# A change to a kernel

A Trainium2 kernel in raw Bass. Each change is traced through the code before it is run; then its result is given, and at the end why.

## The inputs

From the reference program:

~~~python
D_MODEL = 1024
BATCH = 1
SEQ = 256
DEPTH = 2
RET_HEADS = 4
RET_DK = 128
RET_DV = 256
RET_QK = RET_HEADS * RET_DK
RET_V = RET_HEADS * RET_DV
RET_CHUNK = 128
ROPE_BASE = 10000.0
SB_HEADS = 8
SB_DH = 64
SB_W = SB_HEADS * SB_DH
SB_BLOCK = 128
FF = ((8 * D_MODEL + 3 * 256 - 1) // (3 * 256)) * 256
NORM_EPS = 1e-6
IN_SPLITS = (RET_QK, RET_QK, RET_V, RET_V, SB_W, SB_W, SB_W, D_MODEL, D_MODEL)
IN_COLS = sum(IN_SPLITS)
HEAD_DIM = 64
MLA_HEADS = 8
MLA_Q_RANK = 256
MLA_KV_RANK = 128
MLA_NOPE = 64
MLA_ROPE = 32
MLA_V = 64
DSA_HEADS = 4
IDX_HEADS = 8
IDX_DIM = 32
DSA_TOPK_MAX = 256
DIL_CONFIGS = ((128, 1), (512, 4), (2048, 16))
DIL_HEADS = 4
MIX_WIDTH = (MLA_HEADS + DSA_HEADS + DIL_HEADS) * HEAD_DIM
ROPE_THETA = 500000.0
ROT_HEAD_DIMS = HEAD_DIM // 4
ROT_IDX_DIMS = IDX_DIM // 4
Q_BLOCK = 128
N_GROUPS = 4
EXPERTS_PER_GROUP = 8
TOP_K_IN_GROUP = 2
EXPERT_HIDDEN = 256
DEEPNORM_ALPHA = (2.0 * DEPTH) ** 0.25
DEEPNORM_BETA = (8.0 * DEPTH) ** -0.25
def setup_inputs(seed=0):
    out = dict(first_inputs(seed))
    for name, value in second_inputs(seed + 1).items():
        if name != "x":
            out[name + "_2"] = value
    return out
def setup_inputs(seed=0):
    import zlib
    import numpy as np
    out = dict(_drawn_inputs(seed))
    spreads = {}
    factors = {'mla_q_norm_2': 8.0,
     'mla_kv_norm_2': 7.293,
     'router_group_b_2': 7.055,
     'router_expert_b_2': 6.209}
    for name, (base, spread) in spreads.items():
        noise = np.random.default_rng([zlib.crc32(name.encode()), seed]).standard_normal(out[name].shape)
        drawn = base * np.exp(spread * noise) if base else spread * noise
        out[name] = __import__('jax').numpy.asarray(drawn.astype(out[name].dtype))
    for name, factor in factors.items():
        out[name] = (out[name] * factor).astype(out[name].dtype)
    return out
~~~

## The kernel

This version passes the check below. Parts that the changes do not touch are left out, as marked.

~~~python
from contextlib import ExitStack
import concourse.bass as bass
import numpy as np
from concourse import mybir
F32 = mybir.dt.float32
F32R = mybir.dt.float32r
BF16 = mybir.dt.bfloat16
I32 = mybir.dt.int32
U32 = mybir.dt.uint32
ALU = mybir.AluOpType
ACT = mybir.ActivationFunctionType
AX_X = mybir.AxisListType.X
P = 128
LAYERS = 2
SEQ = 256
TT = SEQ // P
D = 1024
KT = D // P
BANKS = 8
RING = 6
HIGH = 3
EXPERT_SLOTS = 12
KINDS = ("gate", "up", "down")
UNIT = 2048
EPS = 1e-6
# ... lines 26 to 28 left out
FF = 2816
PAIRS = FF // (2 * P)
# ... lines 31 to 34 left out
TRI = SEQ + P
HM, NOPE, ROPE, VM = 8, 64, 32, 64
QR, KVR = 256, 128
HD = 64
HI, DI = 8, 32
HX = 4
# ... lines 41 to 61 left out
    def __init__(self, seq, after=None):
        self.start = {} if after is None else {r: after.end(r) for r in set(after.start) | set(after.per)}
        self.per, self.place = {}, {}
        for key, r in seq:
# ... lines 66 to 71 left out
    def before(self, key, layer, more=0):
# ... lines 73 to 78 left out
    def __init__(self, sem, per, start=0):
        self.sem, self.per, self.start = sem, per, start
    def at(self, layer, k):
        return layer * self.per + (self.start + k)
# ... lines 83 to 143 left out
    order = ["C", "A", "B", "q0", "q1", "uq", "ukv", "k0", "k1", "v0", "v1"]
# ... lines 145 to 155 left out
    half = DK // 2
# ... lines 157 to 163 left out
        for j0, i0, n, at in ((0, 0, SEQ, 0), (P, P, P, SEQ)):
# ... lines 165 to 168 left out
    for _, half in ROT.values():
# ... lines 170 to 187 left out
def build(nc, src, out, debug=None):
    banks = mixer_banks()
    units = mixer_units()
# ... lines 191 to 193 left out
    with ctx:
        def sb(name, shape, dt=F32):
            return ctx.enter_context(nc.sbuf_tensor(name, shape, dt))
        def sem(name):
            return ctx.enter_context(nc.semaphore(name))
        def signal(name, per, start=0):
            return Signal(sem(name), per, start)
# ... lines 201 to 209 left out
        def split(view, of_twins=None):
            for name, first, n, of in of_twins or twins:
                reach = sum((count - 1) * step for step, count in [list(d) for d in view.ap][1:])
                if name == view.tensor.name and first <= view.offset and view.offset + reach < first + n:
                    return bass.AP(of, view.offset - first, [[n, P]] + [list(d) for d in view.ap][1:])
            assert view.tensor.dtype == F32R
            return view
        ring, at = sb_split("ring", [P, RING, UNIT])
        twin(ring, at, 0, RING * UNIT)
        ident = sb("ident", [P, P])
        suffix = sb("suffix", [P, P])
        ones = sb("ones", [P, P])
        minus_half = sb("minus_half", [P, 4])
        lstat = sb("lstat", [P, 3, 4])
        H = sb("H", [P, TT, D])
        xn, at = sb_split("xn", [P, TT, D])
        twin(xn, at, 0, TT * D)
        T8, at = sb_split("T8", [P, KT, SEQ])
        twin(T8, at, 0, KT * SEQ)
        T8low = xn.rearrange("p t (k n) -> p (t k) n", n=SEQ)
        high, at = sb_split("high", [P, HIGH, UNIT])
        twin(high, at, 0, HIGH * UNIT)
        gains = sb("gains", [P, 2, KT])
        stat = sb("stat", [P, 8])
# ... lines 234 to 265 left out
        gfinal = carve(D)
# ... lines 267 to 280 left out
        rg = carve(TT, D)
        gr = carve(TT, D)
        gs = carve(TT, D)
# ... lines 284 to 294 left out
        guT = retT[:, 4:8, :]
        guTlow = retTlow[:, 0:4, :]
# ... lines 297 to 302 left out
        before = carve(P)
# ... lines 304 to 381 left out
        filled = [sem(f"filled{b}") for b in range(BANKS)]
        landed = [sem(f"landed{s}") for s in range(EXPERT_SLOTS)]
        unit_read = signal("unit_read", len(CHUNKS) + 3 + 1 + 3 + 2 * PAIRS - 1)
        high_done = signal("high_done", len(units.place))
        low_done = signal("low_done", len(units.place))
# ... lines 387 to 403 stand in the diff
        rotated = signal("rotated", 4)
# ... lines 405 to 429 left out
        ret_gated = signal("ret_gated", 2)
        rT_act = signal("rT_act", 4)
# ... lines 432 to 438 stand in the diff
        gu_mul = signal("gu_mul", 2 * PAIRS)
        gu_high = signal("gu_high", 2 * PAIRS)
        gu_done = signal("gu_done", 2 * PAIRS)
# ... lines 442 to 446 left out
        x_ready = signal("x_ready", 4, TT)
# ... lines 448 to 519 left out
        def bank_of(key):
            return ps[:, banks[key], :]
# ... lines 522 to 524 left out
        for kp in range(4):
# ... lines 526 to 549 left out
        for kp in range(4):
# ... lines 551 to 559 left out
        for by, signal_ in ((BY_ACT, u_act), ([c for c, _, _ in CHUNKS2 if c not in BY_ACT], u_dve)):
# ... lines 561 to 583 left out
        order = list(units.place)
# ... lines 585 to 590 left out
        units_per_step = order.index(("gate", 4)) - order.index(("gate", 2))
        def released(key, l, step=0):
            if key in said_at:
                return unit_read.sem, unit_read.at(l, said_at[key]) + step * said_per_step
            name, u = key
            fill = {"up": ("gu", 2 * u + 1), "down": ("ffn", 3), "w_ret_o": ("ret", 3), "w_sb_o": ("sb", 3),
                    "w_out": ("wo", 3)}.get(name, (name, 1))
            return filled[banks[fill]], banks.before(fill, l) + 1 + step
# ... lines 599 to 605 left out
        def released2(key, l):
            name = key[0]
            if name in KINDS:
                fill = ("gu", 0, key[2]) if name != "down" else ("yg", 0, key[2], 1)
                return filled[banks2[fill]], in_pass(fill, l, key[1]) + 1
            if key in said2_at:
                return unit_read2.sem, unit_read2.at(l, said2_at[key])
            fill = {"uq": ("uq", 3), "ukv": ("ukv", 3), "w_o_2": ("wo", 3)}.get(name, (name, 1))
# ... lines 614 to 624 stand in the diff
            nc.vector.wait_ge(high_done.sem, high_done.at(l, n + 1) + step * units_per_step)
            slot = ring[:, units[order[n]], :]
            nc.vector.tensor_tensor(split(slot), slot, split(high[:, n % HIGH, :]),
                                    ALU.subtract).then_inc(low_done.sem, 1)
        def high_part2(n, l):
            key = split2[n]
            nc.scalar.wait_ge(landed[units2[key]], (units2.before(key, l) + 1) * 16)
            if n >= HIGH:
                nc.scalar.wait_ge(*released2(split2[n - HIGH], l))
            nc.scalar.activation(split(high[:, n % HIGH, 0:used(key)]), ring[:, units2[key], 0:used(key)],
                                 ACT.Copy).then_inc(high2_done.sem, 1)
        def low_part2(n, l):
            nc.vector.wait_ge(high2_done.sem, high2_done.at(l, n + 1))
            slot = ring[:, units2[split2[n]], 0:used(split2[n])]
            nc.vector.tensor_tensor(split(slot), slot, split(high[:, n % HIGH, 0:used(split2[n])]),
                                    ALU.subtract).then_inc(low2_done.sem, 1)
        def product3(acc, stationary, moving, start, stop, of=split):
            (sh, sl), (mh, ml) = [tuple(of(a) for a in pair) for pair in (stationary, moving)]
            nc.tensor.matmul(acc, sh, mh, start=start, stop=False)
            nc.tensor.matmul(acc, sh, ml, start=False, stop=False)
            return nc.tensor.matmul(acc, sl, mh, start=False, stop=stop)
# ... lines 646 to 656 left out
        def _(sp_):
            col = dict(CHUNKS)
            def source(key, l):
# ... lines 660 to 663 left out
                if name in ("gate", "up"):
                    w = src["w_gate_up"].rearrange("l (p k) n -> (l p) k n", k=KT)
                    first = (name == "up") * FF
# ... lines 667 to 677 left out
            def wait_released(key, l):
                sp_.wait_ge(*released(key, l))
            def on_all(row):
                return row.rearrange("(a d) -> a d", a=1).to_broadcast([P, row.shape[0]])
            table_small = [(freq[:, 0, :], src["c_freq"]), (freq[:, 1, :], src["c_sign"]),
# ... lines 683 to 689 stand in the diff
                    sp_.wait_ge(nT_dve.sem, nT_dve.at(l, 0))
# ... lines 691 to 698 stand in the diff
                    if l == 0 and n == RING:
                        for to, of in table_small:
                            sp_.dma_start(to, of, allow_slow_non_contiguous=True).then_inc(first_in, 16)
                    slot = units[key]
                    if n >= RING:
                        wait_released(order[n - RING], l)
# ... lines 705 to 707 left out
                    sp_.dma_start(into(key), source(key, l)).then_inc(landed[slot], 16)
# ... lines 709 to 738 left out
            def into2(key, width=None):
                name = key[0]
                if name in KINDS:
                    slot = expert_slots(name, key[2], key[3])
                    slot = slot if name == "down" else slot[:, KINDS.index(name), :]
                else:
                    slot = ring[:, units2[key], :]
# ... lines 746 to 755 left out
            for l in range(LAYERS):
                for n, key in enumerate(dense):
                    slot = units2[key]
# ... lines 759 to 811 left out
            sp_.wait_ge(x_ready.sem, x_ready.at(LAYERS, 0))
            sp_.dma_start(out.rearrange("b (t p) d -> (b p) t d", p=P), H[:]).then_inc(out_done, 16)
            sp_.wait_ge(out_done, 16)
        @block.tensor
        def _(pe):
            def claim(key, l, more=0):
                old = held_before(banks, key)
                if old is not None:
# ... lines 820 to 828 stand in the diff
                return T8[:, k, cols], T8low[:, k, cols]
            def keep_running(acc, n):
                for _ in range(n):
                    nc.tensor.matmul(acc, ones[:].bitcast(BF16)[:, 0:P],
                                     ones[:].bitcast(BF16).unsqueeze(1).to_broadcast([P, 2, 2 * P]),
# ... lines 834 to 843 stand in the diff
                                          start=(u == 0 and k == 0), stop=(u == 1 and k == 3))
                        if u == 1:
                            mm.then_inc(filled[banks[(c, t)]], 1)
                    if u == 0:
                        mm.then_inc(unit_read.sem, 1)
            def project_turned(c, l):
                for u in range(2):
                    w = weights((c, u), l)
                    for b in range(2):
                        acc = claim((c, b), l) if u == 0 else bank_of((c, b))
                        for j in range(2):
                            cols = slice((2 * b + j) * P, (2 * b + j + 1) * P)
# ... lines 856 to 858 left out
                        if u == 1:
                            mm.then_inc(filled[banks[(c, b)]], 1)
                    if u == 0:
                        mm.then_inc(unit_read.sem, 1)
            def turn(key, a, b, l):
                acc = claim(key, l)
                for j, block_ in enumerate((a, b)):
                    for t in range(TT):
# ... lines 867 to 875 stand in the diff
                    turn((name, b), lambda t: qk[:, which, t, 2 * b * P:(2 * b + 1) * P],
                         lambda t: qk[:, which, t, (2 * b + 1) * P:(2 * b + 2) * P], l)
            def triangle(key, kt_, qt_, l):
                acc = claim(key, l)
                nc.tensor.matmul(acc[:, 0:SEQ], kt_[:, 0:P], qt_, start=True, stop=True)
                nc.tensor.matmul(acc[:, SEQ:TRI], kt_[:, P:SEQ], qt_[:, P:SEQ], start=True,
                                 stop=True).then_inc(filled[banks[key]], 1)
# ... lines 883 to 900 left out
            def retention_out(h, l):
# ... lines 902 to 906 left out
                nc.tensor.matmul(acc[:, DV:2 * DV], ST[:, h, SEQ:TRI], v[1], start=False,
                                 stop=True).then_inc(filled[banks[("ro", h)]], 1)
            def output_product(name, w_name, aT, n_units, l, ready, per_unit):
# ... lines 910 to 926 stand in the diff
                for name, at in (("gate", 0), ("up", SEQ)):
                    w = weights((name, p), l, step)
                    for j in range(2):
                        key = ("gu", 2 * p + j)
                        acc = claim(key, l, step * 4) if name == "gate" else bank_of(key)
                        for k in range(KT):
                            if first and name == "gate" and j == 0:
                                pe.wait_ge(nT_dve.sem, nT_dve.at(l, 8 + k + 1))
                            mm = product3(acc[:, at:at + SEQ], [a[:, k, j * P:(j + 1) * P] for a in w], X(k),
                                          start=(k == 0), stop=(k == KT - 1))
                        if name == "up":
                            mm.then_inc(filled[banks[key]], 1)
                    if name == "gate":
# ... lines 940 to 965 stand in the diff
                project_turned("sk", l)
# ... lines 967 to 995 left out
                for kp in range(4):
                    turn(("rT", kp), lambda t: retn[:, t, 2 * kp * P:(2 * kp + 1) * P],
# ... lines 998 to 1010 stand in the diff
                down(0, l, 0, begin=True)
                with pe.Fori(0, (PAIRS - 3) // 2) as it:
# ... lines 1013 to 1150 left out
            for l in range(LAYERS):
# ... lines 1152 to 1244 left out
                def moe_pass(pass_):
# ... lines 1246 to 1326 left out
                    first = pass_ == 0
# ... lines 1328 to 1375 left out
        def _(act):
            def content(key, l, more=0):
# ... lines 1378 to 1389 stand in the diff
                                             scale=gains[:, w, 2 * kp + j:2 * kp + j + 1]).then_inc(nT_act.sem, 1)
            def leave(key, l, to, signal_, scale=1.0):
                nc.scalar.activation(to, content(key, l), ACT.Copy, scale=scale).then_inc(signal_.sem, 1)
            def leave_high(key, l, to, signal_):
                nc.scalar.activation(split(to), content(key, l)[:, 0:to.shape[1]],
# ... lines 1395 to 1410 stand in the diff
                        leave((name, b), l, flat(to[:, 2 * b:2 * b + 2, :]), sqk_in, scale)
                    high_parts(*{"sq": (8, 9), "sk": (10, 11)}[name])
# ... lines 1413 to 1470 left out
                for t in range(TT):
                    nc.scalar.activation(gs[:, t, :], gs[:, t, :], ACT.Sigmoid).then_inc(gates.sem, 1)
                high_parts(29, 33)
                for kp in range(4):
# ... lines 1475 to 1482 stand in the diff
                        if i >= 4:
                            act.wait_ge(gu_mul.sem, gu_mul.at(l, i - 3) + step * 4)
                        nc.scalar.activation(silu_g[:, i % 4, :], acc[:, 0:SEQ], ACT.Silu).then_inc(g_silu.sem, 1)
                first = order.index(("gate", 2))
# ... lines 1487 to 1490 left out
                with act.Fori(0, (PAIRS - 3) // 2) as it:
                    for p in (2, 3):
                        for n in range(3):
                            high_part(first + 1 + 3 * (p - 2) + n, l, it)
# ... lines 1495 to 1500 stand in the diff
                return bank2(key)
            def leave2(key, l, to, signal_, rows=P, width=512, scale=1.0, at=0):
                acc = content2(key, l)[0:rows, at:at + width]
                nc.scalar.activation(to, acc, ACT.Copy, scale=scale).then_inc(signal_.sem, 1)
# ... lines 1505 to 1511 left out
            for l in range(LAYERS):
# ... lines 1513 to 1522 left out
                for n, (lo, hi) in enumerate(((0, 256), (256, 384))):
                    for t in range(TT):
                        nc.scalar.activation(relu[:, t, lo:hi], U[:, t, lo:hi], ACT.Square,
                                             accum_out=lstat[:, 0, 2 * n + t:2 * n + t + 1]).then_inc(latent_sq.sem, 1)
# ... lines 1527 to 1620 left out
                def more_passes(done):
                    with act.If(passes <= done):
                        skip_pass(PASSES - done)
                    with act.Else():
                        moe_pass(done)
                        if done + 1 < PASSES:
                            more_passes(done + 1)
                more_passes(1)
        @block.vector
        def _(dve):
# ... lines 1631 to 1647 stand in the diff
                        if j == 0:
                            dve.wait_ge(nT_act.sem, nT_act.at(l, 8 * w + k + 2))
                        nc.vector.scalar_tensor_tensor(out=split(T8low[:, k, :]),
                                                       in0=acc[:, j * SEQ:(j + 1) * SEQ],
                                                       scalar=gains[:, w, k:k + 1], in1=split(T8[:, k, :]), op0=ALU.mult,
                                                       op1=ALU.subtract).then_inc(nT_dve.sem, 1)
# ... lines 1654 to 1672 left out
                                        ALU.mult).then_inc(rotated.sem, 1)
            def flat(a):
# ... lines 1675 to 1683 stand in the diff
                c1 = 6.28125
                c2 = float(np.float32(np.round((two_pi - c1) * 2 ** 20) / 2 ** 20))
# ... lines 1686 to 1705 left out
            def signs():
                dve.wait_ge(table_done, 3)
                for t in range(TT):
                    nc.vector.tensor_tensor(rotation[1][:, t, :], rotation[1][:, t, :], freq[:, 1, :],
                                            ALU.mult).then_inc(table_step, 1)
                dve.wait_ge(table_step, N_ANGLES + TT)
            for l in range(LAYERS):
                def low_parts(first, last):
# ... lines 1714 to 1721 stand in the diff
                for which, name in enumerate(("rq", "rk")):
                    low_parts(*((3, 3), (4, 5))[which])
# ... lines 1724 to 1735 left out
                for h in range(HS + 1):
# ... lines 1737 to 1741 left out
                    if h >= 1:
                        g = h - 1
                        dve.wait_ge(ln_done.sem, ln_done.at(l, g + 1))
                        nc.vector.scalar_tensor_tensor(out=sp[:, g, :], in0=z[:, g, :], scalar=0.0,
                                                       in1=lnt[:, g % 2, :], op0=ALU.max,
                                                       op1=ALU.add).then_inc(sp_done.sem, 1)
                    if h == 3:
                        low_part(14, l)
                    if h == 6:
# ... lines 1751 to 1756 stand in the diff
                    if h < HR:
                        acc = content(("ro", h), l)
# ... lines 1759 to 1802 left out
                for i in range(4):
                    t, cols = i // 2, slice(i % 2 * 512, (i % 2 + 1) * 512)
                    nc.vector.tensor_tensor(xn[:, t, cols], content(("ret", i), l), gr[:, t, cols],
                                            ALU.mult).then_inc(ret_out.sem, 1)
                low_parts(32, 33)
                for i in range(4):
# ... lines 1809 to 1835 stand in the diff
                            dve.wait_ge(gu_done.sem, gu_done.at(l, i - 3) + step * 4)
                        dve.wait_ge(g_silu.sem, g_silu.at(l, i + 1) + step * 4)
                        nc.vector.tensor_tensor(gu_full[:, i % 4, :], bank_of(("gu", i))[:, SEQ:2 * SEQ],
                                                silu_g[:, i % 4, :], ALU.mult).then_inc(gu_mul.sem, 1)
                first = order.index(("gate", 2))
# ... lines 1841 to 1844 left out
                with dve.Fori(0, (PAIRS - 3) // 2) as it:
                    for p in (2, 3):
                        for n in range(3):
                            low_part(first + 1 + 3 * (p - 2) + n, l, it)
# ... lines 1849 to 1860 stand in the diff
            def leave2(key, l, to, signal_, rows=P, width=512):
# ... lines 1862 to 1875 left out
            for l in range(LAYERS):
# ... lines 1877 to 1926 left out
                for h in range(HI):
# ... lines 1928 to 1930 left out
                    for t, (lo, hi) in enumerate(((0, P), (P, TRI))):
# ... lines 1932 to 1934 left out
                        else:
                            last = nc.vector.scalar_tensor_tensor(out=score[:, lo:hi], in0=relu[:, h % 2, lo:hi],
# ... lines 1937 to 2074 left out
                for t in range(TT):
                    last = nc.vector.scalar_tensor_tensor(
# ... lines 2077 to 2087 left out
                def make_picks(four, pass_):
                    dve.wait_ge(rank_ready.sem, rank_ready.at(l, 1) + pass_)
                    for t in range(TT):
                        last = nc.vector.scalar_tensor_tensor(
# ... lines 2092 to 2114 left out
                def moe_pass(pass_):
# ... lines 2116 to 2145 left out
                    for d in range(DUOS):
# ... lines 2147 to 2158 left out
                        for half in range(2):
                            cols = slice(half * 512, (half + 1) * 512)
# ... lines 2161 to 2167 left out
                    for i in range(4):
                        t, cols = i // 2, slice(i % 2 * 512, (i % 2 + 1) * 512)
# ... lines 2170 to 2187 left out
                def more_passes(done):
# ... lines 2189 to 2191 left out
                    with dve.Else():
                        moe_pass(done)
                        if done + 1 < PASSES:
                            more_passes(done + 1)
                        else:
                            second_norm(PASSES)
                more_passes(1)
# ... lines 2199 to 2206 stand in the diff
                nc.gpsimd.affine_select(out=blocks, in_=blocks, pattern=[[0, 2], [1, P]], compare_op=ALU.is_gt,
                                        fill=0.0, base=0, channel_multiplier=-1).then_inc(signal_.sem, 1)
            pool.wait_ge(const_set, 1)
            inverse_rms(0, 0)
            for l in range(LAYERS):
# ... lines 2212 to 2219 left out
                for h in range(HR):
                    wait_apart(pool, head_var.sem, head_var.at(l, h + 1))
                    nc.gpsimd.tensor_scalar(rstd[:, h, :], mv[:, h, :, 1], EPS, None, ALU.add).then_inc(pool_step, 1)
                    pool.wait_ge(pool_step, h + 1)
                    nc.gpsimd.tensor_tensor(rstd[:, h, :], rstd[:, h, :], minus_half[:, 0:2],
                                            ALU.pow).then_inc(head_rstd.sem, 1)
                for h in range(HS):
                    causal(h, w_exp, w_masked, l)
                for i in (0, 2):
                    t, cols = i // 2, slice(i % 2 * 512, (i % 2 + 1) * 512)
# ... lines 2230 to 2236 stand in the diff
                        pool.wait_ge(unit_read.sem, unit_read.at(l, said_at["down", (i - 4) // 2])
                                     + step * said_per_step)
                    wait_apart(pool, gu_mul.sem, gu_mul.at(l, i + 1) + step * 4)
                    nc.gpsimd.tensor_copy(split(guT[:, i % 4, :]), gu_full[:, i % 4, :]).then_inc(gu_high.sem, 1)
                    pool.wait_ge(gu_high.sem, gu_high.at(l, i + 1) + step * 4)
                    nc.gpsimd.tensor_tensor(split(guTlow[:, i % 4, :]), gu_full[:, i % 4, :], split(guT[:, i % 4, :]),
                                            ALU.subtract).then_inc(gu_done.sem, 1)
# ... lines 2244 to 2308 left out
    src = {name: nc.dram_tensor(f"in_{name}", a.shape, mybir.dt.from_np(a.dtype), kind="ExternalInput").ap()
           for name, a in arrays.items()}
# ... lines 2311 to 2314 left out
~~~

## The check

Each version is built for the chip and then run in the instruction-level simulator with its race detector on. The run must end, and the outputs must be finite and agree with the reference within bounds. A version can fail by a data race, a semaphore race, a deadlock, NaN or inf, wrong values, a read of memory that it has not written, or a refusal by the build. The simulator fills memory that was never written with NaN and refuses most reads of bytes that still belong to an earlier tile.

## Change 1, to the kernel above

~~~diff
--- before.py
+++ after.py
@@ -387,17 +387,19 @@
         first_in = sem("first_in")
         ident_in = sem("ident_in")
         const_in = sem("const_in")
-        x_in = sem("x_in")
+        x_in = [sem(f"x_in{t}") for t in range(TT)]
+        first_high = sem("first_high")
+        first_low = sem("first_low")
         out_done = sem("out_done")
         const_set = sem("const_set")
         dve_step = sem("dve_step")
         act_step = sem("act_step")
         pool_step = sem("pool_step")
-        h_added = signal("h_added", 8, 3)
-        sumsq = signal("sumsq", 4)
+        h_added = signal("h_added", 8, 4)
+        sumsq = signal("sumsq", 8)
         gains_in = signal("gains_in", 32)
-        meansq = signal("meansq", 2)
-        rms = signal("rms", 2)
+        meansq = signal("meansq", 4)
+        rms = signal("rms", 4)
         xn_done = signal("xn_done", 4)
         nT_act = signal("nT_act", 16)
         nT_dve = signal("nT_dve", 16)
@@ -432,7 +434,8 @@
         rT_dve = signal("rT_dve", 4)
         ret_out = signal("ret_out", 4)
         sb_gated = signal("sb_gated", 4)
-        merged = signal("merged", 4)
+        merged = signal("merged", 2)
+        merged_pool = signal("merged_pool", 2)
         mT_act = signal("mT_act", 4)
         mT_dve = signal("mT_dve", 4)
         g_silu = signal("g_silu", 2 * PAIRS)
@@ -614,11 +617,25 @@
             return filled[banks2[fill]], banks2.before(fill, l) + 1
         def used(key):
             return 4 * COL2[key[0]][1] if key[0] in COL2 else UNIT
+        def first_high_part():
+            nc.scalar.wait_ge(landed[units[order[0]]], 16)
+            for n, done in enumerate((first_high, high_done.sem)):
+                cols = slice(n * UNIT // 2, (n + 1) * UNIT // 2)
+                nc.scalar.activation(split(high[:, 0, cols]), ring[:, units[order[0]], cols],
+                                     ACT.Copy).then_inc(done, 1)
+        def first_low_part():
+            for n, (ready, done) in enumerate(((first_high, first_low), (high_done.sem, low_done.sem))):
+                cols = slice(n * UNIT // 2, (n + 1) * UNIT // 2)
+                nc.vector.wait_ge(ready, 1)
+                slot = ring[:, units[order[0]], cols]
+                nc.vector.tensor_tensor(split(slot), slot, split(high[:, 0, cols]), ALU.subtract).then_inc(done, 1)
         def high_part(n, l, step=0):
             key = order[n]
             nc.scalar.wait_ge(landed[units[key]], (units.before(key, l) + 1 + step) * 16)
             if n >= HIGH:
                 nc.scalar.wait_ge(*released(order[n - HIGH], l, step))
+            elif l > 0:
+                nc.scalar.wait_ge(*released(order[n - HIGH], l - 1))
             nc.scalar.activation(split(high[:, n % HIGH, :]), ring[:, units[key], :],
                                  ACT.Copy).then_inc(high_done.sem, 1)
         def low_part(n, l, step=0):
@@ -683,7 +700,10 @@
                            (pos_i[:], src["positions_2"].rearrange("b (t p) -> p (b t)", p=P))]
             small = [(rope1, src["c_rope"]), (decay, src["c_decay"]), (suffix[:], src["c_suffix"]),
                      (gfinal, on_all(src["norm_final"]))]
-            sp_.dma_start(H[:], src["x"].rearrange("b (t p) d -> (b p) t d", p=P)).then_inc(x_in, 16)
+            for t in range(TT):
+                sp_.dma_start(H[:, t, :], src["x"].rearrange("b (t p) d -> (b p) t d", p=P)[:, t, :]).then_inc(x_in[t], 16)
+                if t == 0:
+                    sp_.dma_start(ident[:], src["c_ident"]).then_inc(ident_in, 16)
             for l in range(LAYERS):
                 if l > 0:
                     sp_.wait_ge(nT_act.sem, nT_act.at(l, 0))
@@ -691,8 +711,6 @@
                 for w, g in enumerate(("norm_mix", "norm_ffn")):
                     sp_.dma_start(gains[:, w, :], src[g][l].rearrange("(p k) -> p k", k=KT)).then_inc(gains_in.sem, 16)
                 for n, key in enumerate(order):
-                    if l == 0 and n == 1:
-                        sp_.dma_start(ident[:], src["c_ident"]).then_inc(ident_in, 16)
                     if l == 0 and n == 3:
                         for to, of in small:
                             sp_.dma_start(to, of, allow_slow_non_contiguous=True).then_inc(const_in, 16)
@@ -820,9 +838,12 @@
                     signal_, k = bank_read[old]
                     pe.wait_ge(signal_.sem, signal_.at(l, k) + more)
                 return bank_of(key)
-            def weights(key, l, step=0):
+            def weights(key, l, step=0, in_halves=False):
                 n = order.index(key)
-                pe.wait_ge(low_done.sem, low_done.at(l, n + 1) + step * units_per_step)
+                if in_halves:
+                    pe.wait_ge(first_low, 1)
+                else:
+                    pe.wait_ge(low_done.sem, low_done.at(l, n + 1) + step * units_per_step)
                 k = 8 if key[0] in ("gate", "up") else 4 if key[0] in dict(CHUNKS) else 2
                 return [a.rearrange("p (k n) -> p k n", k=k) for a in (high[:, n % HIGH, :], ring[:, units[key], :])]
             def X(k, cols=slice(None)):
@@ -834,10 +855,13 @@
                                      start=True, stop=True)
             def project(c, l, piece=None):
                 for u in range(2):
-                    w = weights((c, u), l)
+                    in_halves = piece is not None and l == 0 and u == 0
+                    w = weights((c, u), l, in_halves=in_halves)
                     for t in range(TT):
                         acc = claim((c, t), l) if u == 0 else bank_of((c, t))
                         for k in range(4):
+                            if in_halves and t == 0 and k == 2:
+                                pe.wait_ge(low_done.sem, 1)
                             if piece is not None and t == 0:
                                 pe.wait_ge(nT_dve.sem, nT_dve.at(l, piece + 4 * u + k + 1))
                             mm = product3(acc, X(4 * u + k, slice(t * P, (t + 1) * P)), [a[:, k, :] for a in w],
@@ -867,9 +891,14 @@
                         mm = nc.tensor.transpose(acc[:, j * SEQ + t * P:j * SEQ + (t + 1) * P], block_(t), ident[:])
                 mm.then_inc(filled[banks[key]], 1)
             def turn_norm(name, l, k0):
-                pe.wait_ge(xn_done.sem, xn_done.at(l, k0 + 2))
-                for kp in range(4):
-                    turn((name, kp), lambda t: xn[:, t, 2 * kp::8], lambda t: xn[:, t, 2 * kp + 1::8], l)
+                for t in range(TT):
+                    pe.wait_ge(xn_done.sem, xn_done.at(l, k0 + t + 1))
+                    for k in range(KT):
+                        acc = claim((name, k // 2), l) if t == 0 and k % 2 == 0 else bank_of((name, k // 2))
+                        mm = nc.tensor.transpose(acc[:, k % 2 * SEQ + t * P:k % 2 * SEQ + (t + 1) * P],
+                                                 xn[:, t, k::8], ident[:])
+                        if t == TT - 1 and k % 2 == 1:
+                            mm.then_inc(filled[banks[(name, k // 2)]], 1)
             def turn_heads(name, which, l):
                 pe.wait_ge(roped.sem, roped.at(l, 2 * which + 2))
                 for b in range(2):
@@ -910,17 +939,18 @@
                 for u in range(n_units):
                     w = weights((w_name, u), l)
                     pe.wait_ge(ready.sem, ready.at(l, per_unit * (u + 1)))
-                    for j in range(2):
-                        for i in range(4):
-                            t, half = divmod(i, 2)
-                            if u == 0 and j == 0:
-                                claim((name, i), l)
-                            last = u == n_units - 1 and j == 1
-                            mm = product3(bank_of((name, i)), [a[:, 2 * u + j, t * P:(t + 1) * P] for a in aT],
-                                          [a[:, j, half * 512:(half + 1) * 512] for a in w],
-                                          start=(u == 0 and j == 0), stop=last)
-                            if last:
-                                mm.then_inc(filled[banks[(name, i)]], 1)
+                    by_j = [(j, i) for j in range(2) for i in range(4)]
+                    by_bank = [(j, i) for i in range(4) for j in range(2)]
+                    for j, i in by_bank if u == n_units - 1 else by_j:
+                        t, half = divmod(i, 2)
+                        if u == 0 and j == 0:
+                            claim((name, i), l)
+                        last = u == n_units - 1 and j == 1
+                        mm = product3(bank_of((name, i)), [a[:, 2 * u + j, t * P:(t + 1) * P] for a in aT],
+                                      [a[:, j, half * 512:(half + 1) * 512] for a in w],
+                                      start=(u == 0 and j == 0), stop=last)
+                        if last:
+                            mm.then_inc(filled[banks[(name, i)]], 1)
                     if u < n_units - 1:
                         mm.then_inc(unit_read.sem, 1)
             def gate_up(p, l, step, first=False):
@@ -940,26 +970,32 @@
                         mm.then_inc(unit_read.sem, 1)
             def down(p, l, step, begin=False, end=False):
                 w = weights(("down", p), l, step)
-                for j in range(2):
+                by_j = [(j, i) for j in range(2) for i in range(4)]
+                by_bank = [(j, i) for i in range(4) for j in range(2)]
+                for j, i in by_bank if end else by_j:
                     tile = 2 * p + j
-                    pe.wait_ge(gu_done.sem, gu_done.at(l, tile + 1) + step * 4)
-                    for i in range(4):
-                        t, half = divmod(i, 2)
-                        if begin and j == 0:
-                            claim(("ffn", i), l)
-                        mm = product3(bank_of(("ffn", i)),
-                                      [a[:, tile % 4, t * P:(t + 1) * P] for a in (guT, guTlow)],
-                                      [a[:, j, half * 512:(half + 1) * 512] for a in w],
-                                      start=(begin and j == 0), stop=(end and j == 1))
-                        if end and j == 1:
-                            mm.then_inc(filled[banks[("ffn", i)]], 1)
+                    if i == 0:
+                        pe.wait_ge(gu_done.sem, gu_done.at(l, tile + 1) + step * 4)
+                    t, half = divmod(i, 2)
+                    if begin and j == 0:
+                        claim(("ffn", i), l)
+                    mm = product3(bank_of(("ffn", i)),
+                                  [a[:, tile % 4, t * P:(t + 1) * P] for a in (guT, guTlow)],
+                                  [a[:, j, half * 512:(half + 1) * 512] for a in w],
+                                  start=(begin and j == 0), stop=(end and j == 1))
+                    if end and j == 1:
+                        mm.then_inc(filled[banks[("ffn", i)]], 1)
                 if not end:
                     mm.then_inc(unit_read.sem, 1)
-            pe.wait_ge(ident_in, 16)
             pe.wait_ge(const_set, 1)
             for l in range(LAYERS):
-                keep_running(bank_of(("gu", 2 * PAIRS - 1)), 18)
+                keep_running(bank_of(("gu", 2 * PAIRS - 1)), 18 if l == 0 else 6)
+                if l == 0:
+                    pe.wait_ge(ident_in, 16)
+                pe.wait_ge(h_added.sem, h_added.at(l, 0))
                 turn_norm("nT", l, 0)
+                if l == 0:
+                    keep_running(bank_of(("gu", 2 * PAIRS - 1)), 6)
                 project("rq", l, piece=0)
                 project("rk", l)
                 project_turned("sq", l)
@@ -998,13 +1034,19 @@
                          lambda t: retn[:, t, (2 * kp + 1) * P:(2 * kp + 2) * P], l)
                 output_product("ret", "w_ret_o", (retT, retTlow), 4, l, rT_dve, 1)
                 output_product("sb", "w_sb_o", (sbT, sbTlow), 2, l, sbT_in, 2)
-                keep_running(claim(("mT", 0), l), 10)
-                pe.wait_ge(merged.sem, merged.at(l, 4))
-                for kp in range(4):
-                    turn(("mT", kp), lambda t: xn[:, t, 2 * kp * P:(2 * kp + 1) * P],
-                         lambda t: xn[:, t, (2 * kp + 1) * P:(2 * kp + 2) * P], l)
+                for t in range(TT):
+                    pe.wait_ge(merged.sem, merged.at(l, t + 1))
+                    pe.wait_ge(merged_pool.sem, merged_pool.at(l, t + 1))
+                    for k in range(KT):
+                        acc = claim(("mT", k // 2), l) if t == 0 and k % 2 == 0 else bank_of(("mT", k // 2))
+                        mm = nc.tensor.transpose(acc[:, k % 2 * SEQ + t * P:k % 2 * SEQ + (t + 1) * P],
+                                                 xn[:, t, k * P:(k + 1) * P], ident[:])
+                        if t == TT - 1 and k % 2 == 1:
+                            mm.then_inc(filled[banks[("mT", k // 2)]], 1)
+                    if t == 0:
+                        keep_running(bank_of(("sb", 0)), 3)
                 output_product("wo", "w_out", (T8, T8low), 4, l, mT_dve, 1)
-                keep_running(bank_of(("mT", 3)), 16)
+                keep_running(bank_of(("mT", 3)), 6)
                 turn_norm("nT2", l, 2)
                 gate_up(0, l, 0, first=True)
                 gate_up(1, l, 0)
@@ -1378,12 +1420,13 @@
                 act.wait_ge(filled[banks[key]], banks.before(key, l, more) + 1)
                 return bank_of(key)
             def square_sums(l, k0):
-                for t in range(TT):
-                    act.wait_ge(h_added.sem, h_added.at(l, 2 * k0 - 2 + 2 * t))
-                    nc.scalar.activation(xn[:, t, :], H[:, t, :], ACT.Square,
-                                         accum_out=stat[:, t:t + 1]).then_inc(sumsq.sem, 1)
-            def norm_turned(name, l, w):
-                for kp in range(4):
+                for i in range(4):
+                    t, cols = i // 2, slice(i % 2 * 512, (i % 2 + 1) * 512)
+                    act.wait_ge(h_added.sem, h_added.at(l, 2 * k0 - 3 + i))
+                    nc.scalar.activation(rg[:, t, cols], H[:, t, cols], ACT.Square, scale=D ** -0.5,
+                                         accum_out=stat[:, i:i + 1]).then_inc(sumsq.sem, 1)
+            def norm_turned(name, l, w, first=0, last=3):
+                for kp in range(first, last + 1):
                     acc = content((name, kp), l)
                     for j in range(2):
                         nc.scalar.activation(split(T8[:, 2 * kp + j, :]), acc[:, j * SEQ:(j + 1) * SEQ], ACT.Copy,
@@ -1395,16 +1438,19 @@
                                      ACT.Copy).then_inc(signal_.sem, 1)
             def flat(a):
                 return a.rearrange("p a n -> p (a n)")
-            act.wait_ge(x_in, 16)
             square_sums(0, 0)
             for l in range(LAYERS):
                 def high_parts(first, last):
                     for n in range(first, last + 1):
                         high_part(n, l)
                 act.sem_clear(act_step)
-                high_parts(0, 1)
                 act.wait_ge(gains_in.sem, gains_in.at(l, 32))
-                norm_turned("nT", l, 0)
+                norm_turned("nT", l, 0, 0, 0)
+                if l == 0:
+                    first_high_part()
+                norm_turned("nT", l, 0, 1, 3)
+                if l == 0:
+                    high_parts(1, 1)
                 high_parts(2, 7)
                 for name, to, scale in (("sq", sqT, DS ** -0.5), ("sk", skT, 1.0)):
                     for b in range(2):
@@ -1475,8 +1521,8 @@
                     leave_high(("mT", kp), l, flat(T8[:, 2 * kp:2 * kp + 2, :]), mT_act)
                 high_parts(34, 37)
                 square_sums(l, 2)
+                norm_turned("nT2", l, 1)
                 high_parts(38, 38)
-                norm_turned("nT2", l, 1)
                 def gate(p, step):
                     for i in (2 * p, 2 * p + 1):
                         acc = content(("gu", i), l, step)
@@ -1495,6 +1541,9 @@
                         gate(p, it)
                 high_parts(len(order) - 3, len(order) - 1)
                 gate(PAIRS - 1, 0)
+                if l + 1 < LAYERS:
+                    high_part(0, l + 1)
+                    high_part(1, l + 1)
                 square_sums(l + 1, 0)
             def content2(key, l):
                 act.wait_ge(filled[banks2[key]], banks2.before(key, l) + 1)
@@ -1631,17 +1680,28 @@
             def content(key, l, more=0):
                 dve.wait_ge(filled[banks[key]], banks.before(key, l, more) + 1)
                 return bank_of(key)
-            def normalise(l, k0):
-                dve.wait_ge(sumsq.sem, sumsq.at(l, k0 + 2))
-                nc.vector.tensor_scalar(stat[:, 2:4], stat[:, 0:2], 1.0 / D, EPS, ALU.mult,
-                                        ALU.add).then_inc(meansq.sem, 1)
-                dve.wait_ge(rms.sem, rms.at(l, k0 // 2 + 1))
-                for t in range(TT):
-                    nc.vector.tensor_scalar(xn[:, t, :], H[:, t, :], stat[:, 4 + t:5 + t], None,
-                                            ALU.mult).then_inc(xn_done.sem, 1)
+            def mean_square(l, n, t):
+                dve.wait_ge(sumsq.sem, sumsq.at(l, 4 * n + 2 * t + 2))
+                nc.vector.scalar_tensor_tensor(out=stat[:, 4 + t:5 + t], in0=stat[:, 2 * t:2 * t + 1], scalar=EPS,
+                                               in1=stat[:, 2 * t + 1:2 * t + 2], op0=ALU.add,
+                                               op1=ALU.add).then_inc(meansq.sem, 1)
+            def normalise(l, n, t):
+                dve.wait_ge(rms.sem, rms.at(l, 2 * n + t + 1))
+                nc.vector.tensor_scalar(xn[:, t, :], H[:, t, :], stat[:, 6 + t:7 + t], None,
+                                        ALU.mult).then_inc(xn_done.sem, 1)
+            def add_half(name, i, l):
+                t, cols = i // 2, slice(i % 2 * 512, (i % 2 + 1) * 512)
+                nc.vector.tensor_tensor(H[:, t, cols], content((name, i), l), H[:, t, cols],
+                                        ALU.add).then_inc(h_added.sem, 1)
+            def add_to_h(name, l, at, n):
+                for i in range(3):
+                    add_half(name, i, l)
+                mean_square(at, n, 0)
+                add_half(name, 3, l)
             def norm_turned(name, l, w):
-                content((name, 3), l)
                 for kp in range(4):
+                    if kp == 2:
+                        content((name, 3), l)
                     acc = content((name, kp), l)
                     for j in range(2):
                         k = 2 * kp + j
@@ -1675,9 +1735,12 @@
                 return a.rearrange("p a n -> p (a n)")
             nc.vector.memset(ones[:], 1.0)
             nc.vector.memset(minus_half[:], -0.5).then_inc(const_set, 1)
-            dve.wait_ge(x_in, 16)
-            dve.sem_inc(h_added.sem, 3)
-            normalise(0, 0)
+            for t in range(TT):
+                dve.wait_ge(x_in[t], 16)
+                dve.sem_inc(h_added.sem, 2)
+            for t in range(TT):
+                mean_square(0, 0, t)
+                normalise(0, 0, t)
             def angles():
                 dve.wait_ge(first_in, N_FIRST * 16)
                 two_pi = 2 * np.pi
@@ -1714,8 +1777,9 @@
                     for n in range(first, last + 1):
                         low_part(n, l)
                 dve.sem_clear(dve_step)
-                low_parts(0, 0)
                 dve.wait_ge(gains_in.sem, gains_in.at(l, 32))
+                if l == 0:
+                    first_low_part()
                 norm_turned("nT", l, 0)
                 low_parts(1, 2)
                 dve.wait_ge(const_in, N_CONST * 16)
@@ -1751,6 +1815,8 @@
                         low_part(15, l)
                 for t in range(TT):
                     leave(("rg0", t), l, rg[:, t, 0:512], rg_in)
+                if l == 0:
+                    signs()
                 low_parts(16, 17)
                 steps = 0
                 for h in range(HR + 1):
@@ -1809,27 +1875,23 @@
                     t, cols = i // 2, slice(i % 2 * 512, (i % 2 + 1) * 512)
                     nc.vector.tensor_tensor(gs[:, t, cols], content(("sb", i), l), gs[:, t, cols],
                                             ALU.mult).then_inc(sb_gated.sem, 1)
-                for t in range(TT):
-                    dve.wait_ge(ret_out.sem, ret_out.at(l, 2 * t + 2))
-                    dve.wait_ge(sb_gated.sem, sb_gated.at(l, 2 * t + 2))
-                    nc.vector.tensor_tensor(xn[:, t, 512:D], xn[:, t, 512:D], gs[:, t, 512:D],
-                                            ALU.add).then_inc(merged.sem, 1)
-                content(("mT", 3), l)
+                    if i % 2 == 1:
+                        dve.wait_ge(ret_out.sem, ret_out.at(l, i + 1))
+                        dve.wait_ge(sb_gated.sem, sb_gated.at(l, i + 1))
+                        nc.vector.tensor_tensor(xn[:, t, cols], xn[:, t, cols], gs[:, t, cols],
+                                                ALU.add).then_inc(merged.sem, 1)
                 for kp in range(4):
+                    if kp == 2:
+                        content(("mT", 3), l)
                     leave_low(("mT", kp), l, flat(T8low[:, 2 * kp:2 * kp + 2, :]),
                               flat(T8[:, 2 * kp:2 * kp + 2, :]), mT_act, kp + 1, mT_dve)
-                low_parts(34, 37)
-                if l == 0:
-                    signs()
-                def add_to_h(name):
-                    for i in range(4):
-                        t, cols = i // 2, slice(i % 2 * 512, (i % 2 + 1) * 512)
-                        nc.vector.tensor_tensor(H[:, t, cols], content((name, i), l), H[:, t, cols],
-                                                ALU.add).then_inc(h_added.sem, 1)
-                add_to_h("wo")
-                normalise(l, 2)
+                low_parts(34, 36)
+                add_to_h("wo", l, l, 1)
+                normalise(l, 1, 0)
+                mean_square(l, 1, 1)
+                normalise(l, 1, 1)
                 norm_turned("nT2", l, 1)
-                low_parts(38, 38)
+                low_parts(37, 38)
                 def gate_times_up(p, step):
                     for i in (2 * p, 2 * p + 1):
                         if i >= 4:
@@ -1849,12 +1911,21 @@
                         gate_times_up(p, it)
                 low_parts(len(order) - 3, len(order) - 1)
                 gate_times_up(PAIRS - 1, 0)
-                add_to_h("ffn")
-                dve.wait_ge(h_added.sem, h_added.at(l + 1, 0))
-                normalise(l + 1, 0)
-            dve.wait_ge(xn_done.sem, xn_done.at(LAYERS, 2))
-            for t in range(TT):
-                nc.vector.tensor_tensor(H[:, t, :], xn[:, t, :], gfinal, ALU.mult).then_inc(x_ready.sem, 1)
+                if l + 1 < LAYERS:
+                    low_part(0, l + 1)
+                add_to_h("ffn", l, l + 1, 0)
+                if l + 1 < LAYERS:
+                    normalise(l + 1, 0, 0)
+                    mean_square(l + 1, 0, 1)
+                    normalise(l + 1, 0, 1)
+            def last_norm(t):
+                dve.wait_ge(rms.sem, rms.at(LAYERS, t + 1))
+                nc.vector.scalar_tensor_tensor(out=H[:, t, :], in0=H[:, t, :], scalar=stat[:, 6 + t:7 + t],
+                                               in1=gfinal, op0=ALU.mult, op1=ALU.mult).then_inc(x_ready.sem, 1)
+            dve.wait_ge(h_added.sem, h_added.at(LAYERS, 0))
+            last_norm(0)
+            mean_square(LAYERS, 0, 1)
+            last_norm(1)
             def content2(key, l):
                 dve.wait_ge(filled[banks2[key]], banks2.before(key, l) + 1)
                 return bank2(key)
@@ -2199,8 +2270,10 @@
         @block.gpsimd
         def _(pool):
             def inverse_rms(l, n):
-                pool.wait_ge(meansq.sem, meansq.at(l, n + 1))
-                nc.gpsimd.tensor_tensor(stat[:, 4:6], stat[:, 2:4], minus_half[:, 0:2], ALU.pow).then_inc(rms.sem, 1)
+                for t in range(TT):
+                    pool.wait_ge(meansq.sem, meansq.at(l, 2 * n + t + 1))
+                    nc.gpsimd.tensor_tensor(stat[:, 6 + t:7 + t], stat[:, 4 + t:5 + t], minus_half[:, 0:1],
+                                            ALU.pow).then_inc(rms.sem, 1)
             def causal(h, wait, signal_, l):
                 wait_apart(pool, wait.sem, wait.at(l, h + 1))
                 blocks = sp[:, h, :].rearrange("p (a n) -> p a n", n=P)[:, 0:3:2, :]
@@ -2230,7 +2303,7 @@
                     pool.wait_ge(ret_out.sem, ret_out.at(l, i + 1))
                     pool.wait_ge(sb_gated.sem, sb_gated.at(l, i + 1))
                     nc.gpsimd.tensor_tensor(xn[:, t, cols], xn[:, t, cols], gs[:, t, cols],
-                                            ALU.add).then_inc(merged.sem, 1)
+                                            ALU.add).then_inc(merged_pool.sem, 1)
                 inverse_rms(l, 1)
                 def split_product(i, step):
                     if i >= 4:
~~~

### Trace

1. Inventory, in diff order.
- Semaphores: `x_in` becomes two, and `first_high`, `first_low` and `merged_pool` are new. `h_added` starts at 4; `sumsq` has 8 per layer, `meansq` and `rms` 4, `merged` 2.
- `first_high_part` and `first_low_part` are new. `high_part` gains a wait for n < HIGH when l > 0.
- SP loads H in two DMAs, with `ident` between them.
- PE: `weights` and `project` can work in halves, `turn_norm` is t-outer, and the last unit of `output_product` and `down` is ordered by bank. The `keep_running` calls and the mT turn change.
- ACT: `square_sums` uses four pieces with junk into `rg`. `norm_turned` is split, and high parts 0 and 1 of the next layer move to the layer's end.
- DVE: `mean_square`, `normalise`, `add_half`, `add_to_h`, moved `signs()`, moved low parts, `last_norm`.
- Pool: `inverse_rms` per t, and `merged_pool`.

2. `h_added` counts. DVE does `sem_inc(h_added.sem, 2)` after each `x_in[t]`, giving 2 then 4. `square_sums(0,0)` waits `at(0, -3+i)` = 1,2,3,4, so pieces 0,1 need x_in[0] and pieces 2,3 need x_in[1]. In layer 0, wo adds give 5..8 and ACT waits `at(0,1+i)` = 5..8. The ffn adds give 9..12 and ACT waits `at(1,-3+i)` = 9..12. The end of layer 1 is 20, which equals `at(2,0)`. All agree.

3. `sumsq`, `meansq`, `rms`. `mean_square(l,n,t)` waits `at(l,4n+2t+2)`: 2,4 and 6,8 in layer 0. The last call waits 16+4 = 20, and there are 5×4 = 20 increments. `meansq` gets 2 per norm, so norm (2,0) waits 9 and 10. Pool writes `rms` in the same order. The trailing pool call for l+1 is in left-out lines and existed for the old DVE wait on `rms`.

4. `stat` bytes. Sums are 0:4, means 4:6, inverses 6:8, and the width is 8. Could ACT overwrite `stat[:,0]` while DVE reads it? The next write waits for an `h_added` that DVE raises after the earlier `mean_square`. Could pool overwrite `stat[:,6]` under `normalise`? Its next `meansq` comes later from DVE, whose queue the Trainium skill's PSUM page calls strict FIFO. Values: Square with scale D^-0.5 sums to x²/D, then EPS plus both halves is added, which is the intended mean. Operands are SBUF fp32 with legal [P,1] shapes.

5. H across engines. In `add_to_h`, adds 0..2 come before `mean_square(...,0)`, which needs ACT pieces 0 and 1, which need adds 0 and 1. No cycle. `normalise(l,1,0)` follows `rms`, hence the completed adds of H[:,0]. `last_norm(1)` follows `mean_square(LAYERS,0,1)`, so ACT has finished reading H[:,1] before it is overwritten.

6. Does T8low overwrite xn before PE has read it? T8low k=0..3 is xn[:,0,:] and k=4..7 is xn[:,1,:]. PE does t=0 for all eight k, then t=1, and `filled` for kp=0 rises at t=1, k=1. Matmuls complete in program order by the TensorE page, so every t=0 read is done when kp 0 and 1 are written. `if kp == 2: content((name, 3), l)` covers t=1. The mT turn has the same order and guard, so this closes there too.

7. By-bank order. For u=3 the pairs are (0,0),(1,0),(0,1)...(1,3), and each bank is filled after its own j=1. The start flag applies only at u=0, j=0. DVE reads bank 0 while PE writes the others, which are distinct. Does `normalise` overwrite T8low while wo still reads? `add_half(name,3,l)` waits for the last bank first. In `down(end)`, both gu_done waits occur at i=0, before any use. `unit_read` is still raised after the complete by_j walk.

8. First weight in halves. Each half is 1024 columns, k 0,1 and k 2,3 of 512. PE waits `first_low` at 1, then `low_done` at 1 before k=2. ACT raises `first_high`, then `high_done` to 1; DVE raises `first_low`, then `low_done` to 1. Parts 1 and 2 follow with counts 2 and 3. Of PE, ACT needs only nT0 before `first_high`, and nT0 needs DVE's normalise, which precedes the low part. No cycle.

9. Early parts at l+1. There are 26+10+33 = 69 units, and 69 % 3 = 0, so order[n-3] wraps to the same `high` slot. The printed loop covers indices first+1 to first+24, consistent with three units left at the tail. `high_part(0,1)` waits for order[-3] and `high_part(1,1)` for order[-2], by the same `released` as the ring. PE needs `gate(PAIRS-1)` for its last down, and ACT issued that already. DVE likewise issued `gate_times_up(PAIRS-1)` before `low_part(0,l+1)`. The next layer skips parts 0 and 1 on ACT and 0 on DVE, and `low_parts(1,2)` continues. SP waits for `nT_act.at(l,0)`, already met. Counts stay monotone.

10. Mid-layer moves. Low 36 before the wo adds needs high 36, which needs order[33], w_out unit 1, released inside the wo product. That product needs only low 32..35, issued before. High 38 after nT2 needs filled wo 3. PE's `gate_up(0)` needs 36 and then low 37; DVE issues 37 after `norm_turned`, which needs nothing from gate_up. Consistent.

11. `merged`. DVE raises it at i=1 and 3, pool at i=0 and 2 on `merged_pool`. PE waits t+1 on both, and the ranges of xn are disjoint. Separate semaphores keep the two producers distinguishable.

12. `rg` as junk. Is anything live there? DVE's `leave(("rg0",t)...)` of the next layer follows waits on all `sumsq`. In mid-layer, ACT waits wo adds, downstream of the gated return. What carved memory aliases `rg` in the second part is left out, but DVE's `last_norm(1)` follows all junk writes.

13. `keep_running` banks. `("sb",0)` is written after `merged` t=0, past DVE's read of it. `("mT",3)` is written after mT_dve 4. The call on `("gu",21)` after `turn_norm` at l=0 would destroy nT if they shared a bank. `mixer_banks` is left out, so this cannot be settled. The same holds for sb 0 against mT.

14. `signs()` now runs before the retention loop and waits `table_done` 3. Where ACT raises it is left out. The sign product itself still precedes the second part, and `freq` has been loaded by then.

15. Weighing. Every printed count and ordering closes. The riskiest access is the T8low write over xn, closed by `if kp == 2: content((name, 3), l)`. What remains is unseen bank placement and the place of `table_done`. Expected: the check is met.

Verdict before the run: it passes the check (chance of passing: 72 in 100).

### Result

The version passed the check.

## Why change 1 passed

A near version failed with a semaphore race:

~~~text
SemaphoreRace: DVE (I-20737) increments semaphore 174:merged from 3 to 4 and is not ordered after PE (I-3392)'s wait for it >= 2, which can be met by Pool (I-25020) (incremented it to 1) and also by this update: on hardware the wait may pass after either.
~~~

From that version to this one:

~~~diff
--- before.py
+++ after.py
@@ -435,5 +435,6 @@
         ret_out = signal("ret_out", 4)
         sb_gated = signal("sb_gated", 4)
-        merged = signal("merged", 4)
+        merged = signal("merged", 2)
+        merged_pool = signal("merged_pool", 2)
         mT_act = signal("mT_act", 4)
         mT_dve = signal("mT_dve", 4)
@@ -1035,5 +1036,6 @@
                 output_product("sb", "w_sb_o", (sbT, sbTlow), 2, l, sbT_in, 2)
                 for t in range(TT):
-                    pe.wait_ge(merged.sem, merged.at(l, 2 * t + 2))
+                    pe.wait_ge(merged.sem, merged.at(l, t + 1))
+                    pe.wait_ge(merged_pool.sem, merged_pool.at(l, t + 1))
                     for k in range(KT):
                         acc = claim(("mT", k // 2), l) if t == 0 and k % 2 == 0 else bank_of(("mT", k // 2))
@@ -2302,5 +2304,5 @@
                     pool.wait_ge(sb_gated.sem, sb_gated.at(l, i + 1))
                     nc.gpsimd.tensor_tensor(xn[:, t, cols], xn[:, t, cols], gs[:, t, cols],
-                                            ALU.add).then_inc(merged.sem, 1)
+                                            ALU.add).then_inc(merged_pool.sem, 1)
                 inverse_rms(l, 1)
                 def split_product(i, step):
~~~

The easiest place to break was the mT turn, which now starts on `xn[:, 0, :]` while the adds for t=1 may still be running. DVE adds columns 512 to 1023 and Pool adds columns 0 to 511.

In the near version both raised `merged`, and PE waited `merged.at(l, 2 * t + 2)`, which is 2 for the first trip. Pool's t=0 add and DVE's t=0 add make 2, but so do DVE's t=0 and t=1 adds with Pool's t=0 add missing. Nothing makes DVE's t=1 add wait for that Pool add or for PE's wait on `merged`. The message names this ambiguity: PE's wait for >= 2 can be met by Pool's increment to 1 and also by DVE's increment from 3 to 4. The rule behind the message is that an increment which could also meet an earlier wait must be ordered after that wait or after the increments that the wait counted; here DVE's t=1 increment is ordered after neither.

The passing version raises `merged` from DVE only and `merged_pool` from Pool only, twice each per layer. PE waits `merged.at(l, t + 1)` and `merged_pool.at(l, t + 1)`, so value 1 can only mean that engine's t=0 add. The kernel before the change shared one semaphore safely, because PE waited for all four: `merged.at(l, 4)`.

The T8low overlay on xn also needs its guard: `content((name, 3), l)` at kp 2. What removing it would do is not run.

On a chip. No chip run of this version is shown, and a pass in the simulator leaves that open.

The trace in hindsight. The forecast was right. Step 11 decided it: separate semaphores "keep the two producers distinguishable", though it did not work out the shared count of 2, and step 15 ranked the T8low write as riskier. The counts recompute: `h_added` ends at 4 + 16 = 20, `sumsq` at 20, the last `meansq` waits are 9 and 10, and 26 + 10 + 33 = 69 units. Steps 3, 12, 13 and 14 rested partly on left-out lines. The pass settles, for the simulator only, the bank doubt of step 13 and the `table_done` doubt of step 14.

To carry over. When a wait for all increments of a semaphore is changed to a wait for part of them, check whether two engines raise it. If another mix of their increments can reach the same value, give each producer its own semaphore and wait on both.
